# Expert down-projection reworked: contiguous two-row weight tiles, output halves stacked on partitions, half-height scatter matmuls, and a new order for gather and closing norm

A Trainium2 kernel in Tile, reviewed for correctness before it was run.

## The reference

~~~python
import jax, jax.numpy as jnp
from jax import lax
import numpy as np
D_MODEL = 1024
BATCH = 1
SEQ = 512
DEPTH = 1
CTX_LEN = 256
GRID_W = 64
EPS = 1e-6
CHUNK = 128
A_GROUPS = 8
A_WIDTH = 1024
A_GROUP_DIM = A_WIDTH // A_GROUPS
N_HEADS = 16
N_KV_HEADS = 4
HEAD_DIM = 64
B_WIDTH = N_HEADS * HEAD_DIM
KV_WIDTH = N_KV_HEADS * HEAD_DIM
WINDOW = 128
BLOCK = 128
ROPE_BASE = 10000.0
N_EXPERTS = 16
CAPACITY_FACTOR = 2
D_EXPERT = 2048
OFF_U = 0
OFF_VA = OFF_U + A_WIDTH
OFF_Q = OFF_VA + A_WIDTH
OFF_K = OFF_Q + B_WIDTH
OFF_VB = OFF_K + KV_WIDTH
OFF_GATE = OFF_VB + KV_WIDTH
IN_COLS = OFF_GATE + 2 * D_MODEL
kernel_name = "hybrid_gmlp_window_gqa_ec_moe_dit"
def rmsnorm(x, g):
    xf = x.astype(jnp.float32)
    y = xf * lax.rsqrt(jnp.mean(xf * xf, axis=-1, keepdims=True) + EPS)
    return (y * g.astype(jnp.float32)).astype(x.dtype)
def layernorm(x, g, b):
    xf = x.astype(jnp.float32)
    mu = jnp.mean(xf, axis=-1, keepdims=True)
    var = jnp.mean(jnp.square(xf - mu), axis=-1, keepdims=True)
    y = (xf - mu) * lax.rsqrt(var + EPS)
    return (y * g.astype(jnp.float32) + b.astype(jnp.float32)).astype(x.dtype)
def modulate(h, shift, scale):
    return h * (1 + scale) + shift
def _axis_angles(pos, dim):
    freqs = ROPE_BASE ** (-jnp.arange(0, dim, 2, dtype=jnp.float32) / dim)
    return pos.astype(jnp.float32)[:, None] * freqs[None, :]
def _rotate(x, ang):
    x1, x2 = jnp.split(x.astype(jnp.float32), 2, axis=-1)
    cos = jnp.cos(ang)[None, :, None, :]
    sin = jnp.sin(ang)[None, :, None, :]
    return jnp.concatenate([x1 * cos - x2 * sin, x1 * sin + x2 * cos], axis=-1)
def rope_2d(x, row, col):
    half = x.shape[-1] // 2
    xr, xc = x[..., :half], x[..., half:]
    out = jnp.concatenate([_rotate(xr, _axis_angles(row, half)),
                           _rotate(xc, _axis_angles(col, half))], axis=-1)
    return out.astype(x.dtype)
def chunk_gmlp(u, v, ln_g, ln_b, w_s, b_s):
    Bn, L, _ = v.shape
    v = layernorm(v, ln_g, ln_b)
    vc = v.reshape(Bn, L // CHUNK, CHUNK, A_GROUPS, A_GROUP_DIM)
    mixed = jnp.einsum('gpq,bnqgd->bnpgd', w_s, vc) + b_s.T[None, None, :, :, None]
    return u * mixed.reshape(Bn, L, A_WIDTH)
def window_gqa(q, k, v, k_ctx, v_ctx, sink):
    Bn, L, H, Dh = q.shape
    nb = L // BLOCK
    rep = H // N_KV_HEADS
    scale = HEAD_DIM ** -0.5
    qb = q.reshape(Bn, nb, BLOCK, N_KV_HEADS, rep, Dh)
    def band(t):
        tb = t.reshape(Bn, nb, BLOCK, N_KV_HEADS, Dh)
        tp = jnp.pad(tb, ((0, 0), (1, 1), (0, 0), (0, 0), (0, 0)))
        return jnp.concatenate([tp[:, :-2], tp[:, 1:-1], tp[:, 2:]], axis=2)
    kb, vb = band(k), band(v)
    a_idx = jnp.arange(BLOCK)[:, None]
    s_idx = jnp.arange(3 * BLOCK)[None, :]
    rel = s_idx - BLOCK - a_idx
    sink_l = sink.astype(jnp.float32).reshape(N_KV_HEADS, rep)[None, :, :, None, None]
    vals_ctx = v_ctx.astype(jnp.float32)
    def one_block(args):
        n, qn, kn, vn = args
        key_pos = (n - 1) * BLOCK + s_idx
        mask = (jnp.abs(rel) <= WINDOW) & (key_pos >= 0) & (key_pos < L)
        s_loc = jnp.einsum('bqkrd,bskd->bkrqs', qn, kn, preferred_element_type=jnp.float32) * scale
        s_loc = jnp.where(mask, s_loc, jnp.float32(-1e30))
        s_ctx = jnp.einsum('bqkrd,bskd->bkrqs', qn, k_ctx, preferred_element_type=jnp.float32) * scale
        logits = jnp.concatenate([s_loc, s_ctx], axis=-1)
        m = jnp.maximum(jnp.max(logits, axis=-1, keepdims=True), sink_l)
        p = jnp.exp(logits - m)
        denom = jnp.sum(p, axis=-1, keepdims=True) + jnp.exp(sink_l - m)
        vals = jnp.concatenate([vn.astype(jnp.float32), vals_ctx], axis=1)
        out = jnp.einsum('bkrqs,bskd->bqkrd', p / denom, vals)
        return out.astype(q.dtype)
    xs = (jnp.arange(nb), jnp.moveaxis(qb, 1, 0), jnp.moveaxis(kb, 1, 0), jnp.moveaxis(vb, 1, 0))
    out = lax.map(one_block, xs)
    return jnp.moveaxis(out, 0, 1).reshape(Bn, L, H * Dh)
def expert_choice_ffn(h, w_router, w_gate, w_up, w_down):
    Bn, N, D = h.shape
    cap = max(1, CAPACITY_FACTOR * N // N_EXPERTS)
    logits = jnp.einsum('bnd,de->bne', h, w_router, preferred_element_type=jnp.float32)
    aff = jax.nn.softmax(logits, axis=-1)
    top_w, top_idx = lax.top_k(jnp.swapaxes(aff, 1, 2), cap)
    xe = jax.vmap(lambda hb, ib: hb[ib])(h, top_idx)
    g = jnp.einsum('becd,edf->becf', xe, w_gate)
    u = jnp.einsum('becd,edf->becf', xe, w_up)
    y = jnp.einsum('becf,efd->becd', jax.nn.silu(g) * u, w_down)
    y = y * top_w[..., None].astype(y.dtype)
    return jax.vmap(lambda ib, yb: jnp.zeros((N, D), yb.dtype).at[ib.reshape(-1)].add(yb.reshape(-1, D)))(top_idx, y)
def setup_inputs(seed: int = 0) -> dict:
    key = jax.random.key(seed)
    ks = jax.random.split(key, 24)
    f32 = jnp.float32
    D = D_MODEL
    def nrm(k, shape, s):
        return jax.random.normal(k, shape, f32) * s
    return {
        "x": nrm(ks[0], (BATCH, SEQ, D), 1.0),
        "c": nrm(ks[1], (BATCH, D), 1.0),
        "ctx": nrm(ks[2], (BATCH, CTX_LEN, D), 1.0),
        "c_ctx": nrm(ks[3], (D,), 1.0),
        "w_ada": nrm(ks[4], (DEPTH, D, 6 * D), 0.3 * D ** -0.5),
        "b_ada": nrm(ks[5], (DEPTH, 6 * D), 0.02),
        "norm1_g": 1.0 + nrm(ks[6], (DEPTH, D), 0.05),
        "w_in": nrm(ks[7], (DEPTH, D, IN_COLS), D ** -0.5),
        "b_merge_gate": nrm(ks[8], (DEPTH, 2 * D), 0.02),
        "gmlp_ln_g": 1.0 + nrm(ks[9], (DEPTH, A_WIDTH), 0.05),
        "gmlp_ln_b": nrm(ks[10], (DEPTH, A_WIDTH), 0.02),
        "w_spatial": nrm(ks[11], (DEPTH, A_GROUPS, CHUNK, CHUNK), CHUNK ** -0.5),
        "b_spatial": nrm(ks[12], (DEPTH, A_GROUPS, CHUNK), 0.02),
        "attn_sink": nrm(ks[13], (DEPTH, N_HEADS), 0.5),
        "w_proj_a": nrm(ks[14], (DEPTH, A_WIDTH, D), A_WIDTH ** -0.5),
        "w_proj_b": nrm(ks[15], (DEPTH, B_WIDTH, D), B_WIDTH ** -0.5),
        "w_out": nrm(ks[16], (DEPTH, D, D), D ** -0.5),
        "norm2_g": 1.0 + nrm(ks[17], (DEPTH, D), 0.05),
        "w_router": nrm(ks[18], (DEPTH, D, N_EXPERTS), D ** -0.5),
        "w_exp_gate": nrm(ks[19], (DEPTH, N_EXPERTS, D, D_EXPERT), D ** -0.5),
        "w_exp_up": nrm(ks[20], (DEPTH, N_EXPERTS, D, D_EXPERT), D ** -0.5),
        "w_exp_down": nrm(ks[21], (DEPTH, N_EXPERTS, D_EXPERT, D), D_EXPERT ** -0.5),
        "final_g": 1.0 + nrm(ks[22], (D,), 0.05),
    }
def reference(x, c, ctx, c_ctx, w_ada, b_ada, norm1_g, w_in, b_merge_gate, gmlp_ln_g, gmlp_ln_b,
              w_spatial, b_spatial, attn_sink, w_proj_a, w_proj_b, w_out, norm2_g, w_router,
              w_exp_gate, w_exp_up, w_exp_down, final_g):
    Bn, L, D = x.shape
    rows = L // GRID_W
    row = jnp.repeat(jnp.arange(rows), GRID_W)
    col = jnp.tile(jnp.arange(GRID_W), rows)
    for l in range(DEPTH):
        mod = jax.nn.silu(c) @ w_ada[l] + b_ada[l]
        sh1, sc1, g1, sh2, sc2, g2 = jnp.split(mod[:, None, :], 6, axis=-1)
        mod_ctx = jax.nn.silu(c_ctx) @ w_ada[l] + b_ada[l]
        csh1, csc1 = mod_ctx[:D], mod_ctx[D:2 * D]
        h = modulate(rmsnorm(x, norm1_g[l]), sh1, sc1)
        proj = h @ w_in[l]
        u_a, v_a, q, k, v, gates = jnp.split(proj, [OFF_VA, OFF_Q, OFF_K, OFF_VB, OFF_GATE], axis=-1)
        hc = modulate(rmsnorm(ctx, norm1_g[l]), csh1, csc1)
        kv_ctx = hc @ w_in[l][:, OFF_K:OFF_GATE]
        k_ctx, v_ctx = jnp.split(kv_ctx.reshape(Bn, -1, 2 * N_KV_HEADS, HEAD_DIM), 2, axis=2)
        y_a = chunk_gmlp(jax.nn.gelu(u_a), jax.nn.gelu(v_a), gmlp_ln_g[l], gmlp_ln_b[l],
                         w_spatial[l], b_spatial[l])
        qh = rope_2d(q.reshape(Bn, L, N_HEADS, HEAD_DIM), row, col)
        kh = rope_2d(k.reshape(Bn, L, N_KV_HEADS, HEAD_DIM), row, col)
        vh = v.reshape(Bn, L, N_KV_HEADS, HEAD_DIM)
        y_b = window_gqa(qh, kh, vh, k_ctx, v_ctx, attn_sink[l])
        g_a, g_b = jnp.split(jax.nn.sigmoid(gates + b_merge_gate[l]), 2, axis=-1)
        merged = g_a * (y_a @ w_proj_a[l]) + g_b * (y_b @ w_proj_b[l])
        x = x + g1 * (merged @ w_out[l])
        h2 = modulate(rmsnorm(x, norm2_g[l]), sh2, sc2)
        x = x + g2 * expert_choice_ffn(h2, w_router[l], w_exp_gate[l], w_exp_up[l], w_exp_down[l])
    return rmsnorm(x, final_g)
_drawn_inputs = setup_inputs
def setup_inputs(seed=0):
    import zlib
    import numpy as np
    out = dict(_drawn_inputs(seed))
    spreads = {}
    factors = {'ctx': 8.0,
     'c_ctx': 6.148,
     'b_ada': 5.619,
     'norm1_g': 8.0,
     'b_merge_gate': 8.0,
     'gmlp_ln_g': 8.0,
     'gmlp_ln_b': 8.0,
     'b_spatial': 8.0,
     'attn_sink': 8.0,
     'w_proj_b': 3.535,
     'norm2_g': 8.0}
    for name, (base, spread) in spreads.items():
        noise = np.random.default_rng([zlib.crc32(name.encode()), seed]).standard_normal(out[name].shape)
        drawn = base * np.exp(spread * noise) if base else spread * noise
        out[name] = __import__('jax').numpy.asarray(drawn.astype(out[name].dtype))
    for name, factor in factors.items():
        out[name] = (out[name] * factor).astype(out[name].dtype)
    return out
~~~

## The kernel before

This version passed the check below.

Parts that the change does not touch are left out, as marked.

~~~python
import numpy as np
import concourse.bass as bass
import concourse.tile as tile
from concourse import mybir
F32 = mybir.dt.float32
F32R = mybir.dt.float32r
AF = mybir.ActivationFunctionType
ALU = mybir.AluOpType
AX = mybir.AxisListType
PSUM = bass.MemoryType.PSUM
P = 128
D = 1024
T = 512
NT = 4
CT = 2
KD = 8
H = 16
G = 4
DH = 64
E = 16
CAP = 64
DE = 2048
EPS = 1e-6
NEG = -1e30
NW = 24
TAB_MASK = 0
TAB_C = 1152
TAB_S = 1408
TAB_IOTA = 1664
TAB_ID = 1728
TAB_N = 1856
C_BADA = 0
C_N1 = 16
C_C = 24
C_CCTX = 32
C_BG = 40
C_N2 = 56
C_LG = 64
C_LB = 72
C_FG = 80
C_N = 88
C_FIRST = 40
def shape_tables():
# ... lines 44 to 59 left out
    iota = np.tile(np.arange(1, CAP + 1, dtype=np.float32), (P, 1))
# ... lines 61 to 64 left out
def layer(tc, I, out, dbg=None):
# ... lines 66 to 68 left out
    with ExitStack() as st:
        cp = st.enter_context(tc.tile_pool(name="cp", bufs=1))
        big = st.enter_context(tc.tile_pool(name="big", bufs=NW))
        sm = st.enter_context(tc.tile_pool(name="sm", bufs=6))
        tiny = st.enter_context(tc.tile_pool(name="tiny", bufs=12))
        psb = st.enter_context(tc.tile_pool(name="psb", bufs=4, space=PSUM))
        ps2 = st.enter_context(tc.tile_pool(name="ps2", bufs=2, space=PSUM))
        st.enter_context(tc.manual_schedule())
        def W(dt=F32):
            return big.tile([P, 2048], dt, name="w")
        def S(dt=F32):
            return sm.tile([P, 512], dt, name="s")
        def V(n=4):
            t = tiny.tile([P, 16], F32, name="v")
            return t[:, :n]
        def B(dt=F32):
            return psb.tile([P, 512], dt, name="b")
        def B2():
            return ps2.tile([P, 1024], F32, name="b2")
# ... lines 88 to 95 left out
        tab2 = cp.tile([P, TAB_N - TAB_IOTA], F32, name="tab2")
# ... lines 97 to 102 left out
        idr = cp.tile([P, P], F32R, name="idr")
        dve.tensor_copy(idr, idt)
        mhalf = cp.tile([P, 1], F32, name="mhalf")
# ... lines 106 to 108 left out
        silu_c = cp.tile([P, KD], F32, name="silu_c")
        vT = cp.tile([P, C_N], F32, name="vT")
        modT = cp.tile([P, 16, 2], F32, name="modT")
        sink = cp.tile([P, H], F32, name="sink")
# ... lines 113 to 231 left out
        def mod_rows(h, i):
            if i == 0:
                pms[h] = b2m[:, :512] if h else B()
            for m in range(2):
                for j in range(2):
                    o = 32 * (2 * j + m)
                    pe.matmul(pms[h][o:o + 32, :], sT[:, 2 * i + j, :], ada[h, i][:, j * D + m * 512:j * D + (m + 1) * 512],
                              start=(i == 0), stop=(i == 3))
        def mod_cols(h, fill=lambda: None):
            ms = S()
            dve.tensor_copy(ms, pms[h])
# ... lines 243 to 288 left out
        KS = {}
# ... lines 290 to 413 left out
        QT = {}
        def project_tiles(ci, evict, ahead):
            for t in range(NT):
                wh, wl = split_done[ci]
# ... lines 418 to 452 left out
        VA = []
        def va_chunk(c):
# ... lines 455 to 457 left out
            def evict(t, p):
                d = VA[t // 2][:, (t % 2) * D + c * 256:(t % 2) * D + (c + 1) * 256]
                return [lambda: act.activation(d, p[:, :256], AF.Copy)]
            def ahead(t):
                if c < 3:
                    prep(ci + 1, t)
# ... lines 464 to 467 left out
        SMX = {}
# ... lines 469 to 493 left out
        def attn_exp(g, n):
# ... lines 495 to 498 left out
            for r in range(4):
                act.activation(sm_t[r][:, :w_], sm_t[r][:, :w_], AF.Exp, bias=mx[:, r:r + 1], scale=-1.0,
                               accum_out=den[:, r:r + 1])
                yield
        def attn_norm(g, n):
            sm_t, mx, kts, den = SMX[g, n]
            w_ = len(kts) * P
            for r in range(4):
                if r % 2 == 0:
                    rd = V(2)
                    dve.reciprocal(rd, den[:, r:r + 2])
                if r == 3:
                    act.activation(sm_t[r][:, :w_], sm_t[r][:, :w_], AF.Copy, scale=rd[:, 1:2])
                else:
                    dve.tensor_scalar(sm_t[r][:, :w_], sm_t[r][:, :w_], rd[:, r % 2:r % 2 + 1], None, ALU.mult)
                yield
        def attn_out(g, blk):
            sm_t, mx, kts, den = SMX.pop((g, blk))
            if g % 2 == 0 and blk == 0:
                yb.append(W())
            y = B()
            ss = {}
            def weigh(j):
                s = ss.pop(j)
                for h in range(2):
                    pe.matmul(y[h * 64:(h + 1) * 64, :256], vv[:, kts[j], g, :], s[:, h * 256:(h + 1) * 256],
                              start=(j == 0), stop=(j == len(kts) - 1))
            n = len(kts)
            for j in range(n):
                p = B()
                for r in range(4):
                    pe.transpose(p[:, r * P:(r + 1) * P], sm_t[r][:, j * P:(j + 1) * P], idt)
                ss[j] = S()
                if j % 2 == 0:
                    act.activation(ss[j][:, :512], p, AF.Copy)
                else:
                    dve.tensor_copy(ss[j][:, :512], p)
# ... lines 536 to 542 left out
            yo = yb[-1].rearrange("p (k t) -> p k t", k=4)[:, (g % 2) * 2:(g % 2) * 2 + 2, blk * P:(blk + 1) * P]
            act.activation(yo, y[:, :256].rearrange("p (r t) -> p r t", r=2), AF.Copy)
        def filler():
            for g in range(1, G):
# ... lines 547 to 560 left out
        for i, gn in enumerate(groups):
            more = i + 1 < len(groups)
            sc = attn_scores(*groups[i + 1]) if more else iter(())
            for r, _ in enumerate(attn_norm(*gn)):
# ... lines 565 to 569 left out
            ex = attn_exp(*groups[i + 1]) if more else iter(())
            for jx, x in enumerate(attn_out(*gn)):
                if x:
                    next(fill, None)
                else:
                    if jx == 1:
                        next(fill, None)
                    next(ex, None)
            for _ in ex:
                pass
        act.activation(V(1), mhalf, AF.Gelu_apprx_tanh)
        for _ in fill:
            pass
# ... lines 583 to 586 left out
        wsT = wsp[:, D:].rearrange("p (g q) -> p g q", g=8)
        sp.dma_start(wsr, I["w_spatial"][0].rearrange("g p q -> p g q"))
        bsw = W()
        bsp = bsw[:, :D].rearrange("p (g q) -> p g q", g=8)
        ones = bsw[:, D:D + P]
        gp.memset(ones, 1.0)
        sp.dma_start(bsw[:, :D], bc_rows(I["b_spatial"][0].rearrange("g p -> (g p)"), D))
        for a in range(2):
            p = B()
            for g in range(4):
                pe.transpose(p[:, g * P:(g + 1) * P], wsr[:, a * 4 + g, :], idt)
            act.activation(wsT[:, a * 4:a * 4 + 4, :], p.rearrange("p (g q) -> p g q", g=4), AF.Copy)
        def fold_bias():
            for a in range(2):
                p = B()
                pe.matmul(p, ones, wsT[:, a * 4:a * 4 + 4, :], start=True, stop=True)
                for g in range(a * 4, a * 4 + 4):
                    dve.scalar_tensor_tensor(bsp[:, g, :], p[:, g % 4 * P:(g % 4 + 1) * P], vT[:, C_LB + g:C_LB + g + 1],
                                             bsp[:, g, :], ALU.mult, ALU.add)
        va = lambda t: VA[t // 2][:, (t % 2) * D:(t % 2 + 1) * D]
        def ln_tile(t):
            act.activation(va(t), va(t), AF.Gelu_apprx_tanh)
# ... lines 609 to 613 left out
            m, r = V(1), V(1)
            dve.tensor_scalar(m, mv[:, 1:2], EPS, None, ALU.add)
            gp.tensor_tensor(r, m, mhalf, ALU.pow)
            dve.tensor_scalar(va(t), va(t), mv[:, 0:1], r, ALU.subtract, ALU.mult)
        ya_hi, ya_lo = [W(F32R), W(F32R)], [W(F32R), W(F32R)]
# ... lines 619 to 628 left out
        def mix_tile(g):
            u = us.pop(g)
            pmx = B()
            for n in range(NT):
                pe.matmul(pmx[:, n * P:(n + 1) * P], va(n)[:, g * P:(g + 1) * P], wsT[:, g, :], start=True, stop=True)
            tmp = S()
            dve.scalar_tensor_tensor(tmp[:, :512].rearrange("p (n q) -> p n q", n=NT),
                                     pmx.rearrange("p (n q) -> p n q", n=NT), vT[:, C_LG + g:C_LG + g + 1],
                                     bsp[:, g, None, :].to_broadcast([P, NT, P]), ALU.mult, ALU.add)
            dve.tensor_tensor(u[:, :512], u[:, :512], tmp[:, :512], ALU.mult)
            split(ya_hi[g // 4][:, (g % 4) * T:(g % 4 + 1) * T], ya_lo[g // 4][:, (g % 4) * T:(g % 4 + 1) * T],
# ... lines 640 to 653 left out
        sh2c, a2c, g2c = [cp.tile([P, KD], F32, name=n) for n in ("sh2c", "a2c", "g2c")]
        macc = {}
        adas = {}
        def mod_load(i):
            if i >= 16:
                return
            h, k = divmod(i, KD)
            if k == 0:
                macc[h] = W()
                gp.memset(macc[h], 0.0)
                sp.dma_start(macc[h][0:1, :], I["b_ada"][0:1, 2048 + h * 2048:4096 + h * 2048])
            adas[i] = W()
            sp.dma_start(adas[i], I["w_ada"][0, k * P:(k + 1) * P, 2048 + h * 2048:4096 + h * 2048])
        def mod_step(i):
            h, k = divmod(i, KD)
            w = adas.pop(i)
            for a in range(2):
                c = slice(a * D, (a + 1) * D)
                dve.scalar_tensor_tensor(macc[h][:, c], w[:, c], silu_c[:, k:k + 1], macc[h][:, c], ALU.mult, ALU.add)
        msum = {}
        def mod_sum(h):
            ones = S()[:, :P]
            gp.memset(ones, 1.0)
            m = macc[h]
            if h == 0:
                for a in range(2):
                    p = B()
                    c = slice(a * 512, (a + 1) * 512)
                    pe.matmul(p, ones, m[:, c], start=True, stop=True)
                    dve.tensor_copy(g1b[:, c], p)
            p = B()
            for j in range(4):
                pe.matmul(p[32 * j:32 * j + 32, :], ones[:, :32], m[:, j * 512:(j + 1) * 512], start=True, stop=True)
            msum[h] = S()
            dve.tensor_copy(msum[h], p)
        def mod_turn(h):
            p = B()
            for q in range(4):
                pe.transpose(p[:, q * P:(q + 1) * P], msum[h][:, q * P:(q + 1) * P], idt)
            pv = p.rearrange("p (q j c) -> p j q c", q=4, j=4)[:, :, :, 0]
            by_4 = lambda v: v.rearrange("p (j q) -> p j q", q=4)
            if h == 0:
                dve.tensor_copy(by_4(sh2c), pv[:, 2:])
            else:
                dve.scalar_tensor_tensor(by_4(a2c), pv[:, :2], 1.0, by_4(vT[:, C_N2:C_N2 + KD]), ALU.add, ALU.mult)
                dve.tensor_copy(by_4(g2c), pv[:, 2:])
                wt = S()[:, :KD * E].rearrange("p (k e) -> p k e", k=KD)
                dve.tensor_tensor(wt, wr, sh2c[:, :, None].to_broadcast([P, KD, E]), ALU.mult)
                dve.tensor_tensor(wr, wr, a2c[:, :, None].to_broadcast([P, KD, E]), ALU.mult)
                dve.tensor_reduce(part, wt.rearrange("p k e -> p e k"), axis=AX.X, op=ALU.add)
        part = cp.tile([P, E], F32, name="part")
        def shift_logits():
            ones = S()[:, :P]
            gp.memset(ones, 1.0)
            p = B()
            pe.matmul(p[:, :E], ones, part, start=True, stop=True)
            dve.tensor_copy(lc, p[:, :E])
        mA = [W(), W()]
        yah = lambda k: ya_hi[k // 4][:, (k % 4) * T:(k % 4 + 1) * T]
        yal = lambda k: ya_lo[k // 4][:, (k % 4) * T:(k % 4 + 1) * T]
        ybh = lambda k: yb_hi[k // 4][:, (k % 4) * T:(k % 4 + 1) * T]
        ybl = lambda k: yb_lo[k // 4][:, (k % 4) * T:(k % 4 + 1) * T]
        mg_hi, mg_lo = [], []
        wr = cp.tile([P, KD, E], F32, name="wr")
        lc = cp.tile([P, E], F32, name="lc")
        sp.dma_start(wr, I["w_router"][0].rearrange("(k p) e -> p k e", p=P))
        mod_load(0)
        for side in range(2):
            yh, yl = (yah, yal) if side == 0 else (ybh, ybl)
            for c in range(4):
                i0 = 28 + side * 16 + 4 * c
                if side == 1 and c % 2 == 0:
                    mg_hi.append(W(F32R))
                    mg_lo.append(W(F32R))
                zs = []
                for u_ in range(4):
                    f = 2 * c + u_ % 2
                    wh, wl = tiles[i0 + u_]
                    p = B()
                    ah, al = (hh, hl) if u_ < 2 else (yh, yl)
                    for k in range(KD):
                        mm3(p, wh[:, k], wl[:, k], ah(k), al(k), k == 0, k == KD - 1)
                    prep_tile(i0 + u_ + 2)
                    load((i0 + u_ + 2) // 2 + 1)
                    if side == 0:
                        mod_load(c * 4 + u_ + 1)
                    if side == 1 and c == 0 and u_ == 0:
                        yb_hi, yb_lo = [W(F32R), W(F32R)], [W(F32R), W(F32R)]
                        for i in range(2):
                            split(yb_hi[i], yb_lo[i], yb[i])
                    if u_ < 2:
                        z = S()
                        zs.append(z)
                        act.activation(z, p, AF.Sigmoid, bias=vT[:, C_BG + side * 8 + f:C_BG + side * 8 + f + 1])
                    else:
                        z = zs[u_ - 2]
                        m = mA[f // 4][:, (f % 4) * T:(f % 4 + 1) * T]
                        if side == 0:
                            dve.tensor_tensor(m, p, z, ALU.mult)
                        else:
                            dve.tensor_tensor(z, p, z, ALU.mult)
                            dve.tensor_tensor(z, m, z, ALU.add)
                            split(mg_hi[f // 4][:, (f % 4) * T:(f % 4 + 1) * T],
                                  mg_lo[f // 4][:, (f % 4) * T:(f % 4 + 1) * T], z)
                    if side == 0:
                        mod_step(c * 4 + u_)
                    if (side, c, u_) in ((0, 2, 1), (1, 0, 1)):
                        mod_sum(side)
                    if (side, c, u_) in ((0, 2, 2), (1, 0, 2)):
                        mod_turn(side)
                    if (side, c, u_) == (1, 2, 1):
                        shift_logits()
                    if side == 1 and c == 3 and u_ in (1, 2):
                        for q in range(4):
                            prep(29 + u_, q)
        PARTS = [(0, 512), (512, 512)]
        stream = []
        for e in range(E):
            for k in range(KD):
                stream.append(I["w_exp_gate"][0, e, k * P:(k + 1) * P, :])
            for k in range(KD):
                stream.append(I["w_exp_up"][0, e, k * P:(k + 1) * P, :])
            wd = I["w_exp_down"][0, e].rearrange("(h j p) d -> j p h d", h=2, p=P)
            for c0, n in PARTS:
                per = D // n
                for j in range(0, 8, per):
                    stream.append([wd[j + x][:, :, c0:c0 + n] for x in range(per)])
        ew = {}
        ring = [NW - 2]
        issued = [0]
        def stream_to(n):
            while issued[0] < min(n, len(stream)):
                w = W()
                s = stream[issued[0]]
                if isinstance(s, list):
                    wv = w.rearrange("p (h j d) -> p h j d", h=2, j=len(s))
                    for j in range(len(s)):
                        sp.dma_start(wv[:, :, j], s[j])
                else:
                    sp.dma_start(w, s)
                ew[issued[0]] = w
                issued[0] += 1
        mgh = lambda k: mg_hi[k // 4][:, (k % 4) * T:(k % 4 + 1) * T]
        mgl = lambda k: mg_lo[k // 4][:, (k % 4) * T:(k % 4 + 1) * T]
        acc = [W(), W()]
        xacc = lambda t: acc[t // 2][:, (t % 2) * D:(t % 2 + 1) * D]
        for t in range(NT):
            sp.dma_start(xacc(t), I["x"][0, t * P:(t + 1) * P, :])
        xnw = []
        xn = lambda t: xnw[t // 2][:, (t % 2) * D:(t % 2 + 1) * D]
        rstd2 = cp.tile([P, NT], F32, name="rstd2")
        aff = cp.tile([P, NT, E], F32, name="aff")
        def out_cols(t, c0, n, hooks):
            p = B()[:, :n]
            for k in range(KD):
                wh, wl = split_done[30 + c0 // 512 * 2 + k // 4]
                c = slice(c0 % 512, c0 % 512 + n)
                mm3(p, mgh(k)[:, t * P:(t + 1) * P], mgl(k)[:, t * P:(t + 1) * P], wh[:, k % 4, c], wl[:, k % 4, c],
                    k == 0, k == KD - 1)
                if k + 1 in hooks:
                    hooks[k + 1]()
            return p
        def add_cols(t, c0, n, p):
            c = slice(c0, c0 + n)
            u = S()[:, :n]
            dve.tensor_tensor(u, p, g1b[:, c], ALU.mult)
            dve.tensor_tensor(xacc(t)[:, c], xacc(t)[:, c], u, ALU.add)
            scr = S()
            s1 = V(1)
            act.activation(scr[:, :n], xacc(t)[:, c], AF.Square, accum_out=s1)
            return s1
        def add_squares(t, c0, n, s1):
            m = V(1)
            if t in MS:
                dve.scalar_tensor_tensor(m, s1, 1.0 / D, MS[t], ALU.mult, ALU.add)
            else:
                dve.tensor_scalar(m, s1, 1.0 / D, EPS, ALU.mult, ALU.add)
            MS[t] = m
            if c0 + n == D:
                gp.tensor_tensor(rstd2[:, t:t + 1], m, mhalf, ALU.pow)
        MS = {}
        XT = {}
        lgb = [B2(), B2()]
        lg = lambda t: lgb[t // 2][:, (t % 2) * 512:(t % 2) * 512 + E]
        def turn_cols(t, c0, n, eng):
            p = B()
            for k in range(n // P):
                pe.transpose(p[:, k * P:(k + 1) * P], xacc(t)[:, c0 + k * P:c0 + (k + 1) * P], idt)
            XT[t, c0] = S()
            if eng is act:
                act.activation(XT[t, c0][:, :n], p[:, :n], AF.Copy)
            else:
                dve.tensor_copy(XT[t, c0][:, :n], p[:, :n])
        strips = {}
        pos = cp.tile([P, NT, E], F32, name="pos")
        fold = pos[:, 0]
        dve.tensor_reduce(fold, idt.rearrange("p (j c) -> p c j", j=4)[:, :E], axis=AX.X, op=ALU.add)
        def logit_cols(t, c0, n):
            x = XT.pop((t, c0))
            if n == 512:
                p = B()
                w = wr.rearrange("p k e -> p (k e)")
                for k in range(4):
                    pe.matmul(p[32 * k:32 * k + 32, :P], w[:, k * E:k * E + 32], x[:, k * P:(k + 1) * P],
                              start=True, stop=True)
                dve.tensor_copy(x[:, :P], p[:, :P])
                strips[t] = x
                return
            for i in range(n // P):
                k = c0 // P + i
                pe.matmul(lg(t), x[:, i * P:(i + 1) * P], wr[:, k, :], start=False, stop=(k == KD - 1))
        def add_strips(t):
            pe.matmul(lg(t), strips.pop(t)[:, :P], fold, start=True, stop=False)
        cur = [S(), S()]
        def soft_exp(t):
            l = V(E)
            dve.scalar_tensor_tensor(l, lg(t), rstd2[:, t:t + 1], lc, ALU.mult, ALU.add)
            nm = V(1)
            dve.tensor_reduce(nm, l, axis=AX.X, op=ALU.max, negate=True)
            ex, sm_ = V(E), V(1)
            act.activation(ex, l, AF.Exp, bias=nm, accum_out=sm_)
            return ex, sm_
        def soft_end(t, ex, sm_):
            rs = V(1)
            dve.reciprocal(rs, sm_)
            dve.tensor_scalar(aff[:, t, :], ex, rs, None, ALU.mult)
        def turn_aff(ts):
            p = B()
            for t in ts:
                pe.transpose(p[:E, t * P:(t + 1) * P], aff[:, t, :], idt)
            c = slice(ts[0] * P, (ts[-1] + 1) * P)
            if len(ts) > 1:
                act.activation(cur[0][:E, c], p[:E, c], AF.Copy)
            else:
                dve.tensor_copy(cur[0][:E, c], p[:E, c])
        def keep_warm(after, n=3):
            w = B()
            pe.matmul(w[:8, :8], after[:E, :8], one_t[:, :8], start=True, stop=True)
            w = B()
            for _ in range(n):
                pe.matmul(w, idr, idr[:, None, :].to_broadcast([P, 4, P]), start=True, stop=True)
        one_t = S()[:E]
        gp.memset(one_t, 1.0)
        act.activation(V(1), mhalf, AF.Exp)
        units = [(t, c0, n) for c0, n in ((0, 512), (512, 256), (768, 256)) for t in range(NT)]
        for i, (t, c0, n) in enumerate(units):
            before = units[i - 1] if i else None
            hooks = {4: lambda: turn_cols(*before, act), 7: lambda: logit_cols(*before)} if i else {}
            if strips:
                hooks[3] = lambda: add_strips(units[i - 2][0])
            p = out_cols(t, c0, n, hooks)
            if i in (3, 7):
                stream_to(13 if i == 3 else 15)
            soft = soft_exp(t - 1) if c0 == 768 and t else None
            s1 = add_cols(t, c0, n, p)
            if soft:
                soft_end(t - 1, *soft)
            add_squares(t, c0, n, s1)
            if i < 2:
                for q in range(4):
# ... lines 914 to 931 left out
        for a in range(2):
            c = slice(a * 256, (a + 1) * 256)
            dve.tensor_tensor_scan(cs[:E, c], one_t[:, c], sel[:E, c], cs[:E, 255:256] if a else 0.0, ALU.mult, ALU.add)
            if a == 0:
                keep_warm(cs, 2)
            dve.tensor_tensor(sel[:E, c], cs[:E, c], sel[:E, c], ALU.mult)
            for t in (2 * a, 2 * a + 1):
                pe.transpose(pp[a][:, t % 2 * E:(t % 2 + 1) * E], sel[:E, t * P:(t + 1) * P], idt[:E, :E])
        for a in range(2):
            act.activation(pos[:, 2 * a:2 * a + 2], pp[a][:, :2 * E].rearrange("p (t e) -> p t e", t=2), AF.Copy)
        XE = {}
        def one_hot(e, scale=None):
            oh = S()[:, :512].rearrange("p (t s) -> p t s", t=NT)
            for t in range(NT):
                o = oh[:, t].rearrange("p (h s) -> p h s", h=2)
                if scale is None:
                    dve.tensor_scalar(o, iota, pos[:, t, e:e + 1], None, ALU.is_equal)
                else:
                    dve.tensor_scalar(o, iota, pos[:, t, e:e + 1], scale[:, t:t + 1], ALU.is_equal, ALU.mult)
            return oh
        def to_modulated(e, p, ks, c0=0):
            for k in ks:
                j, h = k % 4, k // 4
                dve.tensor_scalar(XE[e][0][:, j, h], p[:, j * P - c0 + h * CAP:j * P - c0 + (h + 1) * CAP],
                                  a2c[:, k:k + 1], sh2c[:, k:k + 1], ALU.mult, ALU.add)
        def by_feature():
            return S()[:, :512].rearrange("p (j h s) -> p j h s", j=4, h=2)
        def gather_first():
            oh = one_hot(0, rstd2)
            ps, xe = [B(), B()], S()
            XE[0] = by_feature(), None
            def part(a, t):
                for h in range(2):
                    c0 = h * 512 + a * 256
                    pe.matmul(ps[a][h * 64:(h + 1) * 64, :256], oh[:, t, :64], xacc(t)[:, c0:c0 + 256],
                              start=(t == 0), stop=(t == NT - 1))
            for a, t in ((0, 0), (1, 0), (0, 1), (1, 1), (0, 2), (0, 3)):
                part(a, t)
            dve.tensor_copy(xe[:, :P], ps[0][:, :P])
            act.activation(xe[:, P:256], ps[0][:, P:256], AF.Copy)
            part(1, 2)
            part(1, 3)
            act.activation(xe[:, 256:512], ps[1][:, :256], AF.Copy)
            pt = [B(), B()]
            for j in range(4):
                pe.transpose(pt[j // 2][:, j % 2 * P:(j % 2 + 1) * P], xe[:, j * P:(j + 1) * P], idt)
            for ks in ((0, 1), (2, 3), (4, 5), (6, 7)):
                a = ks[0] // 2 % 2
                to_modulated(0, pt[a], ks, a * 256)
        def gather(e):
            oh = one_hot(e)
            p = B()
            for t in range(NT):
                for h in range(2):
                    pe.matmul(p[h * 64:(h + 1) * 64, :], oh[:, t, :64], xn(t)[:, h * 512:(h + 1) * 512],
                              start=(t == 0), stop=(t == NT - 1))
            XE[e] = p, oh
        def gather_turn(e):
            p, oh = XE[e]
            xe = S()
            dve.tensor_copy(xe[:, :P], p[:, :P])
            act.activation(xe[:, P:512], p[:, P:], AF.Copy)
            p = B()
            for j in range(4):
                pe.transpose(p[:, j * P:(j + 1) * P], xe[:, j * P:(j + 1) * P], idt)
            XE[e] = by_feature(), oh
            to_modulated(e, p, range(KD))
        def gather_rest(e):
            xt, ohv = XE[e]
            if e == 0:
                ohv = one_hot(e)
            pw = B()
            for t in range(NT):
                pe.matmul(pw[:, :1], ohv[:, t], aff[:, t, e:e + 1], start=(t == 0), stop=(t == NT - 1))
            tw = V(1)
            dve.tensor_copy(tw, pw[:, :1])
            pt_ = B()
            for t in range(NT):
                pe.transpose(pt_[:, t * P:(t + 1) * P], ohv[:, t], idt)
            oht = S()
            act.activation(oht[:, :512], pt_, AF.Copy)
            XE[e] = (xt, tw, oht)
        g2w = []
        def spread(o, cols):
            ones = S()[:, :P]
            gp.memset(ones, 1.0)
            for a in range(2):
                dg = S()
                gp.tensor_tensor(dg.rearrange("p (k c) -> p k c", k=4), idt[:, None, :].to_broadcast([P, 4, P]),
                                 cols[:, a * 4:a * 4 + 4, None].to_broadcast([P, 4, P]), ALU.mult)
                p = B()
                pe.matmul(p, ones, dg, start=True, stop=True)
                dve.tensor_copy(o[:, a * 512:(a + 1) * 512], p)
        def settle():
            xnw.extend([W(), W()])
            g2w.append(W())
            ring[0] -= 3
            for t in range(NT):
                act.activation(xn(t), xacc(t), AF.Copy, scale=rstd2[:, t:t + 1])
            spread(g2w[0], g2c)
        def take(i):
            if i == KD:
                settle()
            stream_to(i + ring[0])
            return ew.pop(i)
        HT = {}
        def up_half(e, before):
            xt = XE[e][0]
            pp_ = []
            for m in range(2):
                p = B2()
                pp_.append(p)
                for k in range(KD):
                    w = take(e * 24 + m * 8 + k)
                    x = xt[:, k % 4, k // 4, :]
                    for n in range(2):
                        for h in range(2):
                            pe.matmul(p[h * 64:(h + 1) * 64, n * 512:(n + 1) * 512], x,
                                      w[:, h * D + n * 512:h * D + (n + 1) * 512],
                                      start=(k == 0), stop=(k == KD - 1))
                    if before and m == 0 and k % 2:
                        scatter(before[0], 512, 512, before[1], k // 2)
            hs = []
            for n in range(2):
                s = S()
                act.activation(s[:, :512], pp_[0][:, n * 512:(n + 1) * 512], AF.Silu)
                dve.tensor_tensor(s[:, :512], s[:, :512], pp_[1][:, n * 512:(n + 1) * 512], ALU.mult)
                hs.append(s)
            HT[e] = hs
        def turn_hidden(e):
            hT = []
            for n in range(2):
                p = B()
                for j in range(4):
                    pe.transpose(p[:, j * P:(j + 1) * P], HT[e][n][:, j * P:(j + 1) * P], idt)
                s = g2w[0][:, D + n * 512:D + (n + 1) * 512]
                if n:
                    act.activation(s, p, AF.Copy)
                else:
                    dve.tensor_copy(s, p)
                hT.append(s.rearrange("p (j h s) -> p j h s", j=4, h=2))
            HT[e] = hT
        def down(e, x, between):
            hT = HT[e]
            c0, n = PARTS[x]
            per = D // n
            y = B()[:, :n]
            for i in range(8 // per):
                w = take(e * 24 + 16 + c0 // 128 + i).rearrange("p (h j d) -> p h j d", h=2, j=per)
                for jx in range(per):
                    j = per * i + jx
                    for h in range(2):
                        pe.matmul(y[h * 64:(h + 1) * 64, :], hT[j // 4][:, j % 4, h, :], w[:, h, jx, :],
                                  start=(j == 0), stop=(j == 7))
                between(i)
            yw = S()[:, :n]
            dve.scalar_tensor_tensor(yw, y, XE[e][1], g2w[0][:, c0:c0 + n], ALU.mult, ALU.mult)
            return yw
        def scatter(e, c0, n, yw, t):
            p = B()[:, :n]
            pe.matmul(p, XE[e][2][:, t * P:(t + 1) * P], yw, start=True, stop=True)
            c = xacc(t)[:, c0:c0 + n]
            dve.tensor_tensor(c, c, p, ALU.add)
        gather_first()
        pend = None
        for e in range(E):
            if e == E - 1:
                fg = xnw[0][:, :D]
                spread(fg, vT[:, C_FG:C_FG + KD])
            up_half(e, pend)
            turn_hidden(e)
            def ahead(jj):
                if jj == 3 and e == 0:
                    gather_rest(0)
                if jj < 3 and e + 1 < E:
                    (gather, gather_turn, gather_rest)[jj](e + 1)
            yw0 = down(e, 0, ahead)
            if e == E - 1:
                break
            def between(jj):
                for t in ((0, 1), (2,), (3,), ())[jj]:
                    scatter(e, 0, 512, yw0, t)
            pend = (e, down(e, 1, between))
        scr = S()
        fsq = {}
        def square(t, c0, n):
            s1, m = V(1), V(1)
            act.activation(scr[:, :n], xacc(t)[:, c0:c0 + n], AF.Square, accum_out=s1)
            if t in fsq:
                dve.scalar_tensor_tensor(m, s1, 1.0 / D, fsq[t], ALU.mult, ALU.add)
            else:
                dve.tensor_scalar(m, s1, 1.0 / D, EPS, ALU.mult, ALU.add)
            fsq[t] = m
        def close(c0, n, yw, t):
            scatter(e, c0, n, yw, t)
            square(t, c0, n)
            c = xacc(t)[:, c0:c0 + n]
            gp.tensor_tensor(c, c, fg[:, c0:c0 + n], ALU.mult)
        yw1 = down(e, 1, lambda jj: [close(0, 512, yw0, t) for t in ((0,1,2,3), (), (), ())[jj]])
        fr = {}
        def tail(t):
            x = xacc(t)
            act.activation(x[:, :512], x[:, :512], AF.Copy, scale=fr[t])
            dve.scalar_tensor_tensor(x[:, 512:], x[:, 512:], fr[t], fg[:, 512:], ALU.mult, ALU.mult)
            sp.dma_start(out[0, t * P:(t + 1) * P, :], x)
        for t in range(NT + 2):
            if t < NT:
                scatter(e, 512, 512, yw1, t)
            if 1 <= t <= NT:
                square(t - 1, 512, 512)
                fr[t - 1] = V(1)
                gp.tensor_tensor(fr[t - 1], fsq[t - 1], mhalf, ALU.pow)
            if t >= 2:
                tail(t - 2)
_INS = ["x", "c", "ctx", "c_ctx", "w_ada", "b_ada", "norm1_g", "w_in", "b_merge_gate", "gmlp_ln_g", "gmlp_ln_b",
        "w_spatial", "b_spatial", "attn_sink", "w_proj_a", "w_proj_b", "w_out", "norm2_g", "w_router",
        "w_exp_gate", "w_exp_up", "w_exp_down", "final_g"]
def kernel(**inputs):
    import concourse.bacc as bacc
    from concourse.bass_utils import run_bass_kernel_spmd
    nc = bacc.Bacc("TRN2", target_bir_lowering=False, num_devices=1)
    arrays, aps = {}, {}
    for name in _INS + ["tab"]:
        a = shape_tables() if name == "tab" else np.ascontiguousarray(inputs[name])
        arrays[f"in_{name}_dram"] = a
        aps[name] = nc.dram_tensor(f"in_{name}_dram", a.shape, mybir.dt.from_np(a.dtype), kind="ExternalInput").ap()
    o = nc.dram_tensor("out_0_dram", (1, T, D), F32, kind="ExternalOutput").ap()
    with tile.TileContext(nc) as tc:
        layer(tc, aps, o)
    r = run_bass_kernel_spmd(nc, [arrays], core_ids=[0])
    return r.results[0]["out_0_dram"]
~~~

## The change

The down weights now stream as eight [128, 2048] tiles per expert, each partition holding two adjacent weight rows, so every tile is one contiguous-row DMA like the gate and up tiles. The hidden activations are transposed with a column step of 2 to match. The down product then fills one PSUM bank, with output columns 0–511 on partitions 0–63 and 512–1023 on partitions 64–127, so one pass replaces the two column parts. Scatter becomes 64-row matmuls per token tile and column half. The next expert's gather moves ahead of the hidden transpose, and the final norm becomes one short loop.

~~~diff
--- before.py
+++ after.py
@@ -765,33 +765,24 @@
                         shift_logits()
                     if side == 1 and c == 3 and u_ in (1, 2):
                         for q in range(4):
                             prep(29 + u_, q)
-        PARTS = [(0, 512), (512, 512)]
         stream = []
         for e in range(E):
             for k in range(KD):
                 stream.append(I["w_exp_gate"][0, e, k * P:(k + 1) * P, :])
             for k in range(KD):
                 stream.append(I["w_exp_up"][0, e, k * P:(k + 1) * P, :])
-            wd = I["w_exp_down"][0, e].rearrange("(h j p) d -> j p h d", h=2, p=P)
-            for c0, n in PARTS:
-                per = D // n
-                for j in range(0, 8, per):
-                    stream.append([wd[j + x][:, :, c0:c0 + n] for x in range(per)])
+            wd = I["w_exp_down"][0, e].rearrange("(i p j) d -> i p (j d)", p=P, j=2)
+            for i in range(KD):
+                stream.append(wd[i])
         ew = {}
         ring = [NW - 2]
         issued = [0]
         def stream_to(n):
             while issued[0] < min(n, len(stream)):
                 w = W()
-                s = stream[issued[0]]
-                if isinstance(s, list):
-                    wv = w.rearrange("p (h j d) -> p h j d", h=2, j=len(s))
-                    for j in range(len(s)):
-                        sp.dma_start(wv[:, :, j], s[j])
-                else:
-                    sp.dma_start(w, s)
+                sp.dma_start(w, stream[issued[0]])
                 ew[issued[0]] = w
                 issued[0] += 1
         mgh = lambda k: mg_hi[k // 4][:, (k % 4) * T:(k % 4 + 1) * T]
         mgl = lambda k: mg_lo[k // 4][:, (k % 4) * T:(k % 4 + 1) * T]
@@ -1011,25 +1002,34 @@
             oht = S()
             act.activation(oht[:, :512], pt_, AF.Copy)
             XE[e] = (xt, tw, oht)
         g2w = []
+        def diag_rows(cols, a, w):
+            ones = S()[:, :w]
+            gp.memset(ones, 1.0)
+            dg = S()
+            gp.tensor_tensor(dg.rearrange("p (k c) -> p k c", k=4), idt[:, None, :].to_broadcast([P, 4, P]),
+                             cols[:, a * 4:a * 4 + 4, None].to_broadcast([P, 4, P]), ALU.mult)
+            return ones, dg
         def spread(o, cols):
-            ones = S()[:, :P]
-            gp.memset(ones, 1.0)
             for a in range(2):
-                dg = S()
-                gp.tensor_tensor(dg.rearrange("p (k c) -> p k c", k=4), idt[:, None, :].to_broadcast([P, 4, P]),
-                                 cols[:, a * 4:a * 4 + 4, None].to_broadcast([P, 4, P]), ALU.mult)
+                ones, dg = diag_rows(cols, a, P)
                 p = B()
                 pe.matmul(p, ones, dg, start=True, stop=True)
                 dve.tensor_copy(o[:, a * 512:(a + 1) * 512], p)
+        def spread_halves(o, cols):
+            p = B()
+            for a in range(2):
+                ones, dg = diag_rows(cols, a, 64)
+                pe.matmul(p[a * 64:(a + 1) * 64, :], ones, dg, start=True, stop=True)
+            dve.tensor_copy(o, p)
         def settle():
             xnw.extend([W(), W()])
             g2w.append(W())
             ring[0] -= 3
             for t in range(NT):
                 act.activation(xn(t), xacc(t), AF.Copy, scale=rstd2[:, t:t + 1])
-            spread(g2w[0], g2c)
+            spread_halves(g2w[0][:, :512], g2c)
         def take(i):
             if i == KD:
                 settle()
             stream_to(i + ring[0])
@@ -1048,10 +1048,10 @@
                         for h in range(2):
                             pe.matmul(p[h * 64:(h + 1) * 64, n * 512:(n + 1) * 512], x,
                                       w[:, h * D + n * 512:h * D + (n + 1) * 512],
                                       start=(k == 0), stop=(k == KD - 1))
-                    if before and m == 0 and k % 2:
-                        scatter(before[0], 512, 512, before[1], k // 2)
+                    if before and m == 0 and k in (1, 4):
+                        add_rows(*before, (0, 1) if k == 1 else (2, 3))
             hs = []
             for n in range(2):
                 s = S()
                 act.activation(s[:, :512], pp_[0][:, n * 512:(n + 1) * 512], AF.Silu)
@@ -1061,89 +1061,87 @@
         def turn_hidden(e):
             hT = []
             for n in range(2):
                 p = B()
-                for j in range(4):
-                    pe.transpose(p[:, j * P:(j + 1) * P], HT[e][n][:, j * P:(j + 1) * P], idt)
+                for i in range(2):
+                    for j in range(2):
+                        q = 2 * i + j
+                        pe.transpose(p[:, q * P:(q + 1) * P], HT[e][n][:, i * 256 + j:(i + 1) * 256:2], idt)
                 s = g2w[0][:, D + n * 512:D + (n + 1) * 512]
                 if n:
                     act.activation(s, p, AF.Copy)
                 else:
                     dve.tensor_copy(s, p)
-                hT.append(s.rearrange("p (j h s) -> p j h s", j=4, h=2))
+                hT.append(s.rearrange("p (i j h s) -> p i j h s", i=2, j=2, h=2))
             HT[e] = hT
-        def down(e, x, between):
+        def down(e, between):
             hT = HT[e]
-            c0, n = PARTS[x]
-            per = D // n
-            y = B()[:, :n]
-            for i in range(8 // per):
-                w = take(e * 24 + 16 + c0 // 128 + i).rearrange("p (h j d) -> p h j d", h=2, j=per)
-                for jx in range(per):
-                    j = per * i + jx
-                    for h in range(2):
-                        pe.matmul(y[h * 64:(h + 1) * 64, :], hT[j // 4][:, j % 4, h, :], w[:, h, jx, :],
-                                  start=(j == 0), stop=(j == 7))
+            y = B()
+            for i in range(KD):
+                w = take(e * 24 + 16 + i)
+                h, n = divmod(i // 2, 2)
+                for j in range(2):
+                    for c in range(2):
+                        pe.matmul(y[c * 64:(c + 1) * 64, :], hT[n][:, i % 2, j, h, :],
+                                  w[:, j * D + c * 512:j * D + (c + 1) * 512],
+                                  start=(i == 0 and j == 0), stop=(i == KD - 1 and j == 1))
                 between(i)
-            yw = S()[:, :n]
-            dve.scalar_tensor_tensor(yw, y, XE[e][1], g2w[0][:, c0:c0 + n], ALU.mult, ALU.mult)
+            yw = S()[:, :512]
+            dve.scalar_tensor_tensor(yw, y, XE[e][1], g2w[0][:, :512], ALU.mult, ALU.mult)
             return yw
-        def scatter(e, c0, n, yw, t):
-            p = B()[:, :n]
-            pe.matmul(p, XE[e][2][:, t * P:(t + 1) * P], yw, start=True, stop=True)
-            c = xacc(t)[:, c0:c0 + n]
-            dve.tensor_tensor(c, c, p, ALU.add)
+        def put_back(e, yw, ts):
+            ps = {}
+            for t in ts:
+                for c in range(2):
+                    ps[t, c] = B()
+                    r = slice(c * 64, (c + 1) * 64)
+                    pe.matmul(ps[t, c], XE[e][2][r, t * P:(t + 1) * P], yw[r, :], start=True, stop=True)
+            return ps
+        def add_rows(e, yw, ts):
+            ps = put_back(e, yw, ts)
+            for (t, c), p in ps.items():
+                x = xacc(t)[:, c * 512:(c + 1) * 512]
+                dve.tensor_tensor(x, x, p, ALU.add)
         gather_first()
         pend = None
         for e in range(E):
             if e == E - 1:
                 fg = xnw[0][:, :D]
                 spread(fg, vT[:, C_FG:C_FG + KD])
             up_half(e, pend)
+            if e + 1 < E:
+                gather(e + 1)
             turn_hidden(e)
-            def ahead(jj):
-                if jj == 3 and e == 0:
+            if e + 1 < E:
+                gather_turn(e + 1)
+            def ahead(i):
+                if i == 1 and e == 0:
                     gather_rest(0)
-                if jj < 3 and e + 1 < E:
-                    (gather, gather_turn, gather_rest)[jj](e + 1)
-            yw0 = down(e, 0, ahead)
-            if e == E - 1:
-                break
-            def between(jj):
-                for t in ((0, 1), (2,), (3,), ())[jj]:
-                    scatter(e, 0, 512, yw0, t)
-            pend = (e, down(e, 1, between))
+                if i == 4 and e + 1 < E:
+                    gather_rest(e + 1)
+            pend = (e, down(e, ahead))
         scr = S()
-        fsq = {}
-        def square(t, c0, n):
-            s1, m = V(1), V(1)
-            act.activation(scr[:, :n], xacc(t)[:, c0:c0 + n], AF.Square, accum_out=s1)
-            if t in fsq:
-                dve.scalar_tensor_tensor(m, s1, 1.0 / D, fsq[t], ALU.mult, ALU.add)
-            else:
-                dve.tensor_scalar(m, s1, 1.0 / D, EPS, ALU.mult, ALU.add)
-            fsq[t] = m
-        def close(c0, n, yw, t):
-            scatter(e, c0, n, yw, t)
-            square(t, c0, n)
-            c = xacc(t)[:, c0:c0 + n]
-            gp.tensor_tensor(c, c, fg[:, c0:c0 + n], ALU.mult)
-        yw1 = down(e, 1, lambda jj: [close(0, 512, yw0, t) for t in ((0,1,2,3), (), (), ())[jj]])
         fr = {}
-        def tail(t):
-            x = xacc(t)
-            act.activation(x[:, :512], x[:, :512], AF.Copy, scale=fr[t])
-            dve.scalar_tensor_tensor(x[:, 512:], x[:, 512:], fr[t], fg[:, 512:], ALU.mult, ALU.mult)
-            sp.dma_start(out[0, t * P:(t + 1) * P, :], x)
-        for t in range(NT + 2):
+        for t in range(NT + 1):
             if t < NT:
-                scatter(e, 512, 512, yw1, t)
-            if 1 <= t <= NT:
-                square(t - 1, 512, 512)
-                fr[t - 1] = V(1)
-                gp.tensor_tensor(fr[t - 1], fsq[t - 1], mhalf, ALU.pow)
-            if t >= 2:
-                tail(t - 2)
+                add_rows(*pend, (t,))
+                sq = []
+                for c in range(2):
+                    s1 = V(1)
+                    act.activation(scr[:, :512], xacc(t)[:, c * 512:(c + 1) * 512], AF.Square, accum_out=s1)
+                    sq.append(s1)
+                x0 = xacc(t)[:, :512]
+                gp.tensor_tensor(x0, x0, fg[:, :512], ALU.mult)
+                m0, m1 = V(1), V(1)
+                dve.tensor_scalar(m0, sq[0], 1.0 / D, EPS, ALU.mult, ALU.add)
+                dve.scalar_tensor_tensor(m1, sq[1], 1.0 / D, m0, ALU.mult, ALU.add)
+                fr[t] = V(1)
+                gp.tensor_tensor(fr[t], m1, mhalf, ALU.pow)
+            if t:
+                x = xacc(t - 1)
+                act.activation(x[:, :512], x[:, :512], AF.Copy, scale=fr[t - 1])
+                dve.scalar_tensor_tensor(x[:, 512:], x[:, 512:], fr[t - 1], fg[:, 512:], ALU.mult, ALU.mult)
+                sp.dma_start(out[0, (t - 1) * P:t * P, :], x)
 _INS = ["x", "c", "ctx", "c_ctx", "w_ada", "b_ada", "norm1_g", "w_in", "b_merge_gate", "gmlp_ln_g", "gmlp_ln_b",
         "w_spatial", "b_spatial", "attn_sink", "w_proj_a", "w_proj_b", "w_out", "norm2_g", "w_router",
         "w_exp_gate", "w_exp_up", "w_exp_down", "final_g"]
 def kernel(**inputs):
~~~

## The check

The check is the build for the chip, then a run in the instruction-level simulator with its race detector on. The run must end, and the outputs must be finite and agree with the reference within bounds. The ways it can end:

A. it passes
B. a data race: two accesses to the same memory (SBUF, PSUM or DRAM) that nothing orders, a PSUM bank conflict among them
C. a semaphore race: a wait that different increments can meet, or an increment or clear that is not ordered with a wait and can change what the wait sees
D. deadlock or hang: instructions wait on each other for ever, whether the build finds the cycle, the simulator stops, or the run times out
E. NaN or inf turns up in an output or on the way
F. wrong values: finite, but they differ from the reference by more than the check allows
G. a read of memory that was never written or still holds another tile's data, or an access out of bounds
H. the build refuses the kernel: no space, an operand or instruction that the hardware rules do not allow, or a check of the builder such as low-precision accumulation
I. the chip stops the program with an error

## The review, before the run

**Feature indexing, the main risk.**
- `wd` puts row f = 256i + 2p + j at `w[p, j*D + d]`.
- `up_half` leaves `hs[n][h*64+s, c]` holding f = 1024h + 512n + c.
- `turn_hidden` takes columns `i*256 + j:(i+1)*256:2`. That is 128 columns for both values of j, so row p of block q = 2i+j holds f = 1024h + 512n + 256i + 2p + j.
- The weight tile index must therefore be 4h + 2n + i. `h, n = divmod(i // 2, 2)` with `i % 2` gives exactly that for 0..7.
- The rearrange `(i j h s)` matches q*128 + h*64 + s.

**Output layout.**
- `y[c*64+s]` holds d = 512c + col.
- `spread_halves` puts g2[512a + col] on partitions 64a..64a+63, which is the same layout.
- `tw` comes from a one-hot whose slots are written twice, `(h s)`. Each half therefore carries the slot weight, and `oht[r]` is the one-hot for either half.
- The old code summed the two partition halves in the scatter. The new code contracts only 64 rows per half, so nothing is counted twice.

**PSUM groups.**
- In `y`, the two c groups lie in different quadrants. Each starts at i=0, j=0 and stops at i=7, j=1, so neither start clears the other's bits.
- `spread_halves` uses the same quadrant split.
- `put_back` runs row tiles 0 and 64 back to back, and the Trainium skill's PSUM page warns against two row tiles writing one bank at once. Each `ps[t, c]` is its own `B()`, hence its own bank. A bank is reused only after the DVE add has read it.

**PSUM slots (`psb`, 4).**
- `add_rows` with two tiles takes all four. At k=1 nothing else is live: `y` was consumed into `yw`, and `gather_turn` and `gather_rest` for this expert are finished.
- Gather `p` plus two from `turn_hidden` plus one from `gather_turn` is at most four.
- `down` holds `y` plus `pw` and `pt_`.

**SBUF slots (`sm`, 6).**
- Entering `up_half(e)`, the live tiles are `xt(e)`, `oht(e)`, `yw(e-1)` and `oht(e-1)`, four in all. The last two go after k=4.
- Adding `hs` twice, `oh`, `xe` and `xt(e+1)` stays within six, because `hs` is released by transposes emitted before `gather_turn`.
- The tightest point is `spread` at e=15: four live, plus `ones` and `dg`, is six. The a=1 pair waits for the a=0 matmul, which depends on nothing later.
- In `settle` the count is `xt(0)` plus four, five in all.

**Weight ring.**
- There are still 24 tiles per expert, and `take(e*24+16+i)` agrees.
- After `settle`, 19 + 2 + 3 = 24 slots.
- The three new W tiles may wait for tiles 7–9. The PE matmul in `spread_halves` does not wait on `g2w`, so PE goes on and frees them.

**Order.**
- `gather(1)` follows `up_half(0)`, where `take(8)` ran `settle`, so `xn` is written. `settle` also precedes any update of `xacc` by `add_rows`.
- `gather_rest(0)` at i=1 supplies `tw` before `yw` needs it.
- `fg` overwrites `xnw[0]` only after `gather(15)`.
- The hT columns of `g2w` are rewritten after the previous `down` reads them; Tile tracks this.

**Closing norm.** Both squares read raw `xacc` before gp scales the first half. EPS is added once. `fr[t]` is used one trip later. Rows `(t-1)*P:t*P` cover 0..511.

**Uninitialised reads.** Columns 512–1023 of `g2w[0]` are no longer written or read. `ones[:, :64]` is filled before use.

**Numerics.** Everything is fp32. Only the summation order changes, and routing is untouched.

**Least trust.** The step-2 slice with an odd start (255 columns must count as 128) and the K=64 fp32 matmul at partition 64 in `put_back`. Both look legal: operand start partitions agree at 64, and a step of 2 is an ordinary access pattern.

A 87%, B 2%, C 1%, D 3%, E 1%, F 2%, G 1%, H 3%, I 0%

Forecast: A

## The result

The version passed the check. It also gave the right result on a Trainium2 chip.

## Why

**Feature order.** The contraction is right only if the transposed hidden rows and the down weights agree on which feature sits on which partition.
- `rearrange("(i p j) d -> i p (j d)", p=P, j=2)` puts row 256i + 2p + j in half j of tile i.
- `HT[e][n][:, i * 256 + j:(i + 1) * 256:2]` selects 128 columns for both j. For j = 1 the span is 255 columns, still 128 at step 2.
- `hs[n]` on partition h*64+s starts at feature 1024h + 512n, so the matching weight tile is 4h + 2n + i. That is what `divmod(i // 2, 2)` and `i % 2` decode.
- Contiguous columns in the transpose, or h and n swapped, would give finite wrong values and no build error. The shapes would be unchanged.

**What the partition halves mean.** Before the change, `y[h * 64:(h + 1) * 64, :]` held two partial sums over the two halves of the features. The 128-row scatter added them together. Now the halves hold different output columns.
- `put_back` therefore contracts only `r = slice(c * 64, (c + 1) * 64)`. A scatter over all 128 rows would have added columns 512–1023 into columns 0–511.
- `tw` is a [P, 1] scalar, so both halves need the slot weight. The 128-wide `ohv[:, t]` in `gather_rest` gives it.
- The old scatter needed the one-hot repeated in both halves too, and that version passed.
- g2 has to follow the same split, and `spread_halves` writes `p[a * 64:(a + 1) * 64, :]`.

**PSUM.** The two c groups of `y` share a bank and are open together. The Trainium skill's page "PSUM — Partial Sum Buffer" says that a start clears accumulation bits per bank and per 32-partition quadrant. Partitions 0–63 and 64–127 share no quadrant, so neither start disturbs the other group.
- In `put_back` each product has its own `ps[t, c] = B()`. Two row tiles never write one bank together.
- `add_rows` takes at most two token tiles, so four banks, which is all of `psb`. Three tiles would ask for a fifth bank before any add in code order had freed one; not run.

**SBUF slots.** The tightest place in `sm` is `spread` before the last expert: features, `oht` of two experts, one `yw`, plus `ones` and `dg`, six of six.
- The second `ones` and `dg` wait only for the first pair's matmul. It stands earlier in the code and needs nothing later.

**Weight ring.** In code order, `settle` writes `xn` and `g2w` before the matmuls on tiles 8 and 9. At that point 29 tiles have been issued into 22 slots, so the new W tiles need the slots of tiles 7, 8 and 9.
- ACT and DVE are the waiters and PE is the holder. The PE matmuls in `spread_halves` read only `ones` and `dg`, so PE passes them and frees tiles 8 and 9.
- Afterwards 19 ring slots, two `acc` and three new tiles make 24.

**Order of the gather.** `gather(1)` follows `up_half(0)`, in which `take(8)` ran `settle`, so `xn` is written. `add_rows` first changes `xacc` in `up_half(1)`, after `xn` was copied from it. `fg` overwrites `xnw[0]` in trip 15, while `gather(15)` was emitted in trip 14.

**Closing loop.** Both Square activations read `xacc` before the gp multiply by `fg` changes the first half. Swapped, the norm would include the gain.

**Not settled.** No run leaves any of these parts out, so what each slip would do is read from the code. Neither timing nor the size of the error margin is shown.

## On a chip

A simulator pass alone leaves open whether the chip accepts the 64-row matmuls that start at partition 64 and the row-tile pairs issued back to back; the Trainium skill's PSUM page says that two row tiles of one tiling mode writing one bank and quadrant at once collide, and the code gives each product its own `B()`. Here the version also gave the right result on a Trainium2 chip, which settles that for the run made.

## The review in hindsight

The forecast was right. The deciding step was the feature algebra: "The weight tile index must therefore be 4h + 2n + i", checked against `divmod(i // 2, 2)` for all eight tiles. It ties the DMA layout, the strided transpose and the loop index together.

The second was noticing that the old scatter summed the partition halves and that the new one contracts 64 rows per half. That settled a change of meaning that no shape would have exposed.

The slot counts were done with numbers: four of four `psb` banks in `add_rows`, six of six `sm` slots in `spread`, and 24 W slots after `settle`. The `settle` wait was closed by showing that the PE matmul in `spread_halves` does not wait on `g2w`.

The two places named for least trust, the odd-start step-2 slice and the matmul at partition 64, both turned out legal. No real flaw stands out.

## What to carry to other kernels

When a weight layout changes so that a partition holds several adjacent rows, write the feature number as a formula on both operands and check it for every loop index, because a mismatch can keep all shapes legal. When partition halves change from partial sums to separate columns, check every later reader: the contraction range, the per-partition scalars and the gain layout. When gathers or scatters move, recount the banks and slots at the fullest point, and confirm that whatever frees a slot does not wait on the tile that wants it.
